# Staging of the r, k and v column tasks in the RWKV column phase

A Trainium2 kernel in Tile, reviewed for correctness before it was run.

## The reference

~~~python
import jax, jax.numpy as jnp
from jax import lax
import numpy as np
D_MODEL = 1024
BATCH = 1
SEQ = 2048
DEPTH = 1
GRID_W = 64
CTX_LEN = 256
D_MIX = D_MODEL
RET_DIM = 64
RET_WIDTH = D_MIX // 2
RET_HEADS = RET_WIDTH // RET_DIM
RWKV_DIM = 64
RWKV_WIDTH = D_MIX - RET_WIDTH
RWKV_HEADS = RWKV_WIDTH // RWKV_DIM
DECAY_LORA = 64
ICLR_LORA = 64
GATE_LORA = 128
CHUNK = 128
CONV_W = 3
N_EXPERTS = 16
EC_CAPACITY = 2
D_EXPERT = D_MODEL
ROPE_BASE = 10000.0
NORM_EPS = 1e-6
RWKV_GN_EPS = 64e-5
RET_COLS = 5 * RET_WIDTH
RWKV_SPLITS = (RWKV_WIDTH, RWKV_WIDTH, RWKV_WIDTH, DECAY_LORA, DECAY_LORA, ICLR_LORA, GATE_LORA, GATE_LORA)
RWKV_COLS = sum(RWKV_SPLITS)
D_IN = RET_COLS + RWKV_COLS
kernel_name = 'hybrid_retention_rwkv7_ecmoe_dit_layer'
def split_cols(u, sizes):
    outs, start = [], 0
    for s in sizes:
        outs.append(u[..., start:start + s])
        start += s
    return outs
def flip(t):
    return jnp.flip(t, axis=1)
def rms_norm(x, g):
    xf = x.astype(jnp.float32)
    y = xf * lax.rsqrt(jnp.mean(xf * xf, axis=-1, keepdims=True) + NORM_EPS)
    return (y * g.astype(jnp.float32)).astype(x.dtype)
def head_rms(y):
    y = y * lax.rsqrt(jnp.mean(y * y, axis=-1, keepdims=True) + NORM_EPS)
    return y.reshape(y.shape[0], y.shape[1], -1)
def depthwise_conv(x, w):
    return lax.conv_general_dilated(x, w[:, None, :].astype(x.dtype), window_strides=(1,), padding='SAME',
                                    dimension_numbers=('NWC', 'WIO', 'NWC'), feature_group_count=x.shape[-1])
def axial_rope(x):
    n_tok, d = x.shape[1], x.shape[-1]
    rows = n_tok // GRID_W
    row = jnp.repeat(jnp.arange(rows, dtype=jnp.float32), GRID_W)
    col = jnp.tile(jnp.arange(GRID_W, dtype=jnp.float32), rows)
    n_freq = d // 4
    freq = ROPE_BASE ** (-jnp.arange(n_freq, dtype=jnp.float32) / n_freq)
    ang = jnp.concatenate([row[:, None] * freq, col[:, None] * freq], axis=-1)[None, :, None, :]
    cos, sin = jnp.cos(ang), jnp.sin(ang)
    x1, x2 = x[..., : d // 2], x[..., d // 2:]
    return jnp.concatenate([x1 * cos - x2 * sin, x2 * cos + x1 * sin], axis=-1)
def retention_scan(q, k, v, log_gamma, s0):
    B, T, H, d = q.shape
    n = T // CHUNK
    to_chunks = lambda t: t.reshape(B, n, CHUNK, H, d).transpose(1, 0, 3, 2, 4)
    idx = jnp.arange(CHUNK, dtype=jnp.float32)
    rel = idx[:, None] - idx[None, :]
    decay_in = jnp.where(rel >= 0, jnp.exp(jnp.maximum(rel, 0.0) * log_gamma[:, None, None]), 0.0)
    q_dec = jnp.exp((idx + 1.0) * log_gamma[:, None])[..., None]
    k_dec = jnp.exp((CHUNK - 1.0 - idx) * log_gamma[:, None])[..., None]
    chunk_dec = jnp.exp(CHUNK * log_gamma)[:, None, None]
    def step(S, inp):
        qc, kc, vc = inp
        scores = jnp.einsum('bhid,bhjd->bhij', qc, kc) * decay_in
        out = jnp.einsum('bhij,bhjd->bhid', scores, vc) + jnp.einsum('bhid,bhde->bhie', qc * q_dec, S)
        S = S * chunk_dec + jnp.einsum('bhjd,bhje->bhde', kc * k_dec, vc)
        return S, out
    S_fin, ys = lax.scan(step, s0, (to_chunks(q), to_chunks(k), to_chunks(v)))
    return ys.transpose(1, 0, 3, 2, 4).reshape(B, T, H, d), S_fin
def retention_group(u, uc, need_ctx):
    def split_heads(t):
        q, k, v, gf, gb = split_cols(t.astype(jnp.float32), (RET_WIDTH,) * 5)
        hd = lambda a: a.reshape(a.shape[0], a.shape[1], RET_HEADS, RET_DIM)
        return hd(q), hd(k) * RET_DIM ** -0.5, hd(v), gf, gb
    q, k, v, gf, gb = split_heads(u)
    qc, kc, vc, gfc, gbc = split_heads(uc)
    q, k = axial_rope(q), axial_rope(k)
    log_gamma = jnp.log1p(-jnp.exp2(-5.0 - jnp.arange(RET_HEADS, dtype=jnp.float32)))
    s0 = jnp.zeros((u.shape[0], RET_HEADS, RET_DIM, RET_DIM), jnp.float32)
    yc_f, sc_f = retention_scan(qc, kc, vc, log_gamma, s0)
    yc_b, sc_b = retention_scan(flip(qc), flip(kc), flip(vc), log_gamma, s0)
    y_f, _ = retention_scan(q, k, v, log_gamma, sc_f)
    y_b, _ = retention_scan(flip(q), flip(k), flip(v), log_gamma, sc_b)
    lat = jax.nn.silu(gf) * head_rms(y_f) + jax.nn.silu(gb) * head_rms(flip(y_b))
    if not need_ctx:
        return lat, None
    ctx_out = jax.nn.silu(gfc) * head_rms(yc_f) + jax.nn.silu(gbc) * head_rms(flip(yc_b))
    return lat, ctx_out
def rwkv_prepare(u, w0, w2, a0, a2, g2, k_k, k_a, r_k):
    u = u.astype(jnp.float32)
    B, T, _ = u.shape
    r, k, v, wl_f, wl_b, al, gl_f, gl_b = split_cols(u, RWKV_SPLITS)
    heads = lambda t: t.reshape(B, T, RWKV_HEADS, RWKV_DIM)
    def decay(wl, w0_d, w2_d):
        w_log = -jax.nn.softplus(-(w0_d + jnp.tanh(wl) @ w2_d)) - 0.5
        return heads(jnp.exp(-jnp.exp(w_log)))
    iclr = jax.nn.sigmoid(a0 + al @ a2)
    kk = heads(k * k_k)
    kk = kk / jnp.maximum(jnp.linalg.norm(kk, axis=-1, keepdims=True), 1e-12)
    k_mod = heads(k * (1.0 + (iclr - 1.0) * k_a))
    r, v = heads(r), heads(v)
    bonus = (jnp.sum(r * k_mod * r_k.reshape(RWKV_HEADS, RWKV_DIM), axis=-1, keepdims=True) * v).reshape(B, T, -1)
    g_f = jax.nn.sigmoid(gl_f) @ g2[0]
    g_b = jax.nn.sigmoid(gl_b) @ g2[1]
    return (r, decay(wl_f, w0[0], w2[0]), decay(wl_b, w0[1], w2[1]), k_mod, v, -kk, kk * heads(iclr), g_f, g_b, bonus)
def rwkv7_scan(r, w, k, v, a, b, s0):
    def step(S, inp):
        r_t, w_t, k_t, v_t, a_t, b_t = inp
        sa = jnp.einsum('bhvk,bhk->bhv', S, a_t)
        S = S * w_t[:, :, None, :] + sa[..., None] * b_t[:, :, None, :] + v_t[..., None] * k_t[:, :, None, :]
        return S, jnp.einsum('bhvk,bhk->bhv', S, r_t)
    xs = tuple(jnp.moveaxis(t, 1, 0) for t in (r, w, k, v, a, b))
    S_fin, ys = lax.scan(step, s0, xs)
    return jnp.moveaxis(ys, 0, 1), S_fin
def rwkv_group_norm(y, w, b):
    mu = jnp.mean(y, axis=-1, keepdims=True)
    var = jnp.mean((y - mu) ** 2, axis=-1, keepdims=True)
    yn = ((y - mu) * lax.rsqrt(var + RWKV_GN_EPS)).reshape(y.shape[0], y.shape[1], -1)
    return yn * w + b
def rwkv_group(rw, rwc, w0, w2, a0, a2, g2, k_k, k_a, r_k, lnx_w, lnx_b, need_ctx):
    r, w_f, w_b, k, v, a, b, g_f, g_b, bonus = rwkv_prepare(rw, w0, w2, a0, a2, g2, k_k, k_a, r_k)
    rc, wc_f, wc_b, kc, vc, ac, bc, gc_f, gc_b, bonus_c = rwkv_prepare(rwc, w0, w2, a0, a2, g2, k_k, k_a, r_k)
    s0 = jnp.zeros((rw.shape[0], RWKV_HEADS, RWKV_DIM, RWKV_DIM), jnp.float32)
    yc_f, sc_f = rwkv7_scan(rc, wc_f, kc, vc, ac, bc, s0)
    yc_b, sc_b = rwkv7_scan(*[flip(t) for t in (rc, wc_b, kc, vc, ac, bc)], s0)
    y_f, _ = rwkv7_scan(r, w_f, k, v, a, b, sc_f)
    y_b, _ = rwkv7_scan(*[flip(t) for t in (r, w_b, k, v, a, b)], sc_b)
    lat = g_f * (rwkv_group_norm(y_f, lnx_w, lnx_b) + bonus) + g_b * (rwkv_group_norm(flip(y_b), lnx_w, lnx_b) + bonus)
    if not need_ctx:
        return lat, None
    ctx_out = (gc_f * (rwkv_group_norm(yc_f, lnx_w, lnx_b) + bonus_c)
               + gc_b * (rwkv_group_norm(flip(yc_b), lnx_w, lnx_b) + bonus_c))
    return lat, ctx_out
def token_mix(h, hc, w_in, conv_w, w0, w2, a0, a2, g2, k_k, k_a, r_k, lnx_w, lnx_b, w_out, need_ctx):
    u, uc = h @ w_in, hc @ w_in
    ret_lat, ret_ctx = retention_group(u[..., :RET_COLS], uc[..., :RET_COLS], need_ctx)
    rw = depthwise_conv(u[..., RET_COLS:], conv_w)
    rwc = depthwise_conv(uc[..., RET_COLS:], conv_w)
    rwkv_lat, rwkv_ctx = rwkv_group(rw, rwc, w0, w2, a0, a2, g2, k_k, k_a, r_k, lnx_w, lnx_b, need_ctx)
    lat = jnp.concatenate([ret_lat, rwkv_lat], axis=-1).astype(h.dtype) @ w_out
    if not need_ctx:
        return lat, None
    ctx_out = jnp.concatenate([ret_ctx, rwkv_ctx], axis=-1).astype(hc.dtype) @ w_out
    return lat, ctx_out
def ec_moe(h, w_router, w_gate, w_up, w_down):
    B, T, D = h.shape
    cap = max(1, EC_CAPACITY * T // N_EXPERTS)
    affinity = jax.nn.softmax((h @ w_router).astype(jnp.float32), axis=-1)
    gate_vals, tok_idx = lax.top_k(jnp.swapaxes(affinity, 1, 2), cap)
    xs = jax.vmap(lambda hb, ib: hb[ib])(h, tok_idx)
    hid = jax.nn.silu(jnp.einsum('becd,edf->becf', xs, w_gate)) * jnp.einsum('becd,edf->becf', xs, w_up)
    ye = jnp.einsum('becf,efd->becd', hid, w_down) * gate_vals[..., None].astype(h.dtype)
    return jax.vmap(lambda yb, ib: jnp.zeros((T, D), yb.dtype).at[ib.reshape(-1)].add(yb.reshape(-1, D)))(ye, tok_idx)
def setup_inputs(seed: int = 0) -> dict:
    key = jax.random.key(seed)
    ks = jax.random.split(key, 24)
    nrm = lambda k, shape, s: s * jax.random.normal(k, shape, jnp.float32)
    L, D, W, E, F = DEPTH, D_MODEL, RWKV_WIDTH, N_EXPERTS, D_EXPERT
    return {
        'x': nrm(ks[0], (BATCH, SEQ, D), 1.0),
        'c': nrm(ks[1], (BATCH, D), 1.0),
        'ctx': nrm(ks[2], (BATCH, CTX_LEN, D), 1.0),
        'c_ctx': nrm(ks[3], (D,), 1.0),
        'w_mod': nrm(ks[4], (L, D, 6 * D), 0.5 * D ** -0.5),
        'b_mod': nrm(ks[5], (L, 6 * D), 0.02),
        'norm_gains': 1.0 + nrm(ks[6], (L, 4, D), 0.1),
        'w_in': nrm(ks[7], (L, D, D_IN), D ** -0.5),
        'rwkv_conv': jnp.array([0.3, 1.0, 0.3], jnp.float32)[None, :, None] + nrm(ks[8], (L, CONV_W, RWKV_COLS), 0.05),
        'rwkv_w0': jnp.linspace(-6.0, -1.0, W, dtype=jnp.float32) + nrm(ks[9], (L, 2, W), 0.1),
        'rwkv_w2': nrm(ks[10], (L, 2, DECAY_LORA, W), 0.5 * DECAY_LORA ** -0.5),
        'rwkv_a0': nrm(ks[11], (L, W), 0.1),
        'rwkv_a2': nrm(ks[12], (L, ICLR_LORA, W), 0.5 * ICLR_LORA ** -0.5),
        'rwkv_g2': nrm(ks[13], (L, 2, GATE_LORA, W), GATE_LORA ** -0.5),
        'rwkv_k_k': 0.85 + nrm(ks[14], (L, W), 0.05),
        'rwkv_k_a': 1.0 + nrm(ks[15], (L, W), 0.05),
        'rwkv_r_k': nrm(ks[16], (L, W), 0.1),
        'rwkv_lnx_w': 1.0 + nrm(ks[17], (L, W), 0.1),
        'rwkv_lnx_b': nrm(ks[18], (L, W), 0.02),
        'w_out': nrm(ks[19], (L, D_MIX, D), D_MIX ** -0.5),
        'w_router': nrm(ks[20], (L, D, E), D ** -0.5),
        'w_gate': nrm(ks[21], (L, E, D, F), D ** -0.5),
        'w_up': nrm(ks[22], (L, E, D, F), D ** -0.5),
        'w_down': nrm(ks[23], (L, E, F, D), F ** -0.5),
    }
def reference(x, c, ctx, c_ctx, w_mod, b_mod, norm_gains, w_in, rwkv_conv, rwkv_w0, rwkv_w2, rwkv_a0, rwkv_a2,
              rwkv_g2, rwkv_k_k, rwkv_k_a, rwkv_r_k, rwkv_lnx_w, rwkv_lnx_b, w_out, w_router, w_gate, w_up, w_down):
    for i in range(DEPTH):
        need_ctx = i < DEPTH - 1
        sh1, sc1, gt1, sh2, sc2, gt2 = jnp.split((jax.nn.silu(c) @ w_mod[i] + b_mod[i])[:, None, :], 6, axis=-1)
        csh1, csc1, cgt1, csh2, csc2, cgt2 = jnp.split(jax.nn.silu(c_ctx) @ w_mod[i] + b_mod[i], 6, axis=-1)
        g_pre_mix, g_post_mix, g_pre_ffn, g_post_ffn = norm_gains[i]
        h = rms_norm(x, g_pre_mix) * (1.0 + sc1) + sh1
        hc = rms_norm(ctx, g_pre_mix) * (1.0 + csc1) + csh1
        mix, mix_c = token_mix(h, hc, w_in[i], rwkv_conv[i], rwkv_w0[i], rwkv_w2[i], rwkv_a0[i], rwkv_a2[i],
                               rwkv_g2[i], rwkv_k_k[i], rwkv_k_a[i], rwkv_r_k[i], rwkv_lnx_w[i], rwkv_lnx_b[i],
                               w_out[i], need_ctx)
        x = x + gt1 * rms_norm(mix, g_post_mix)
        h2 = rms_norm(x, g_pre_ffn) * (1.0 + sc2) + sh2
        x = x + gt2 * rms_norm(ec_moe(h2, w_router[i], w_gate[i], w_up[i], w_down[i]), g_post_ffn)
        if need_ctx:
            ctx = ctx + cgt1 * rms_norm(mix_c, g_post_mix)
            hc2 = rms_norm(ctx, g_pre_ffn) * (1.0 + csc2) + csh2
            ctx = ctx + cgt2 * rms_norm(ec_moe(hc2, w_router[i], w_gate[i], w_up[i], w_down[i]), g_post_ffn)
    return x
_drawn_inputs = setup_inputs
def setup_inputs(seed=0):
    import zlib
    import numpy as np
    out = dict(_drawn_inputs(seed))
    spreads = {}
    factors = {'rwkv_lnx_b': 6.423}
    for name, (base, spread) in spreads.items():
        noise = np.random.default_rng([zlib.crc32(name.encode()), seed]).standard_normal(out[name].shape)
        drawn = base * np.exp(spread * noise) if base else spread * noise
        out[name] = __import__('jax').numpy.asarray(drawn.astype(out[name].dtype))
    for name, factor in factors.items():
        out[name] = (out[name] * factor).astype(out[name].dtype)
    return out
~~~

## The kernel before

This version read memory that it had not written, or went out of bounds:

~~~text
RuntimeError: Attempt to read data for sbuf tensor km_1235 (id: 196) accessed memory that's potentially conflicting with
  - wait_141 (line 221, id: 26)
  - lw_597 (line 365, id: 98)
~~~

Parts that the change does not touch are left out, as marked.

~~~python
from contextlib import ExitStack
import numpy as np
import concourse.bass as bass
import concourse.tile as tile
from concourse import mybir
from concourse._compat import with_exitstack
F32 = mybir.dt.float32
F32R = mybir.dt.float32r
BF16 = mybir.dt.bfloat16
I32 = mybir.dt.int32
AF = mybir.ActivationFunctionType
OP = mybir.AluOpType
AX = mybir.AxisListType
PSUM = bass.MemoryType.PSUM
D = 1024
T = 2048
TC = 256
HD = 64
W = 512
KT = 8
RET = 2560
COLS = 4544
EPS = 1e-6
GN_EPS = 64e-5
DECAY_RATE = float(np.exp(np.float32(-0.5)))
P_CONV, P_W0, P_A0, P_KK, P_KA, P_RK, P_G, P_B = 0, 48, 56, 60, 64, 68, 72, 80
P_N = 96
def constants():
# ... lines 29 to 62 left out
    c["scan"] = np.concatenate([np.tile(m, (2, 1)), np.tile(off, (2, 1)), half], 1).astype(f)
    return c
CONSTS = constants()
# ... lines 66 to 68 left out
def body(ctx: ExitStack, tc, a, out, scratch, stop=None, only=None):
    nc = tc.nc
    g = K()
    consts = ctx.enter_context(tc.tile_pool(name="consts", bufs=1))
    ident = consts.tile([128, 128], F32, name="ident")
# ... lines 74 to 80 left out
    prm = consts.tile([128, P_N], F32, name="prm")
    eps1 = consts.tile([128, 1], F32, name="eps1")
    nc.vector.memset(eps1, EPS)
    NTOK = T + TC
# ... lines 85 to 96 left out
    PARTS = [[(1, 0, 256), (0, 0, 512)], [(0, 512, 512), (0, 1024, 256)], [(0, 1280, 512), (0, 1792, 256)]]
# ... lines 98 to 100 left out
    DONE = object()
    HALOS = {511: 0, 512: 1, 1279: 2, 1280: 3}
    WIDTH = 772
    def columns_phase():
        with ExitStack() as es:
            u = K()
            big = es.enter_context(tc.tile_pool(name="ub", bufs=2))
            one = es.enter_context(tc.tile_pool(name="u1", bufs=1))
            u.wp = es.enter_context(tc.tile_pool(name="uw", bufs=2))
            u.blk = one.tile([128, 128], F32, name="blk")
            nc.sync.dma_start(out=u.blk, in_=a["c_blk"])
            u.centre = one.tile([128, 128], F32, name="centre")
            nc.sync.dma_start(out=u.centre, in_=a["c_centre"])
            u.pps = pps = es.enter_context(tc.tile_pool(name="up", bufs=1, space=PSUM))
            csk = one.tile([128, KT, 2], F32, name="csk")
            u.s1 = s1 = one.tile([128, KT, 2], F32, name="s1")
            u.sh1 = sh1 = one.tile([128, KT, 2], F32, name="sh1")
            halo = one.tile([128, KT, 2, 4], F32R, name="halo")
            u.nk_k = one.tile([128, 4], F32, name="nk_k")
            u.ka1 = one.tile([128, 4], F32, name="ka1")
            wv = w_mod.rearrange("(k p) n -> p k n", p=128)
            pp = ExitStack()
            pool = pp.enter_context(tc.tile_pool(name="pp", bufs=1))
            craw = pool.tile([16, 128], F32, name="craw")
# ... lines 125 to 127 left out
            for j in range(2):
                wm.append(pool.tile([128, KT, 256], F32, name="wm", bufs=2))
                nc.sync.dma_start(out=wm[j], in_=wv[:, :, 256 * j:256 * j + 256])
            raw = pool.tile([128, 128], F32, name="praw")
# ... lines 132 to 146 left out
            def normed(src, n, rows):
                xt = one.tile([128, D], F32, name="hx", bufs=3)
                for r0, ap in rows:
                    nc.sync.dma_start(out=xt[r0:r0 + ap.shape[0], :], in_=ap)
                junk = one.tile([128, D], BF16, name="hjunk")
                ss = one.tile([128, 1], F32, name="hss", bufs=4)
# ... lines 153 to 157 left out
            def turned(tiles, n, k):
                pt = pps.tile([128, 512], F32, name="ht", bufs=2)
# ... lines 160 to 162 left out
            def modulated(src, k, s, hi, lo, m):
                h = one.tile([128, 512], F32, name="hh", bufs=2)
# ... lines 165 to 184 left out
            def new():
                return (big.tile([128, KT, WIDTH], F32R, name="hi"), big.tile([128, KT, WIDTH], F32R, name="lo"))
# ... lines 187 to 211 left out
            zero = one.tile([128, KT, 1], F32, name="zero")
            nc.vector.memset(zero, 0.0)
            pt = pps.tile([128, 512], F32, name="pz", bufs=2)
            turn(pt[:, 0:16], craw, ident[:16, :16])
            cs = pool.tile([128, 16], F32, name="cs")
# ... lines 217 to 220 left out
            wait = pool.tile([128, KT, 768], F32, name="wait")
# ... lines 222 to 228 left out
            pt = pps.tile([128, 512], F32, name="pz", bufs=2)
            for j in range(8):
                if j >= 2:
                    wm.append(pool.tile([128, KT, 256], F32, name="wm", bufs=2))
                    nc.sync.dma_start(out=wm[j], in_=wv[:, :, 256 * j:256 * j + 256])
                ps = pps.tile([128, 258], F32, name="pu", bufs=3)
                for k in range(KT):
                    mm(ps[0:2, 0:256], csk[:, k, :], wm[j][:, k, :], start=(k == 0), stop=(k == KT - 1))
                mrow = pool.tile([2, 256], F32, name="mrow2", bufs=2)
# ... lines 238 to 241 left out
            pr = pps.tile([128, 512], F32, name="pz", bufs=2)
# ... lines 243 to 262 left out
            u.tp = es.enter_context(tc.tile_pool(name="ut", bufs=1))
            u.csk = csk
            lnb = u.tp.tile([128, W], F32, name="lnb")
# ... lines 266 to 284 left out
    MK = 2
    def mod_rows(u, pieces):
        for j in pieces:
            cols = slice(2048 + 256 * j, 2048 + 256 * j + 256)
            acc = u.tp.tile([128, 256], F32, name="macc")
            for k in range(KT):
                if k % MK == 0:
                    wk = u.tp.tile([128, MK, 256], F32, name="mw", bufs=2)
# ... lines 293 to 298 left out
            row = u.tp.tile([1, 256], F32, name="mrow")
            nc.sync.dma_start(out=row, in_=b_mod[:, cols])
            yield
            ps = u.pps.tile([128, 512], F32, name="ht", bufs=2)
# ... lines 303 to 306 left out
    ones1 = consts.tile([128, 1], F32, name="ones1")
    nc.vector.memset(ones1, 1.0)
    def u_cols(u, hi, lo, pieces, prep, rows):
        wp, tp, pps, lnb = u.wp, u.tp, u.pps, u.lnb
        wv = w_in.rearrange("(k p) n -> p k n", p=128)
        NP = len(pieces)
        ntok = sum(p[2] for p in pieces)
        offs = [sum(p[2] for p in pieces[:i]) for i in range(NP)]
        def weights(*cols):
            h = wp.tile([128, KT, 256], F32R, name="whi")
            l = wp.tile([128, KT, 256], F32R, name="wlo")
            n = sum(m for _, m in cols)
            for k in range(0, KT, 2):
                raw = wp.tile([128, 2, 256], F32, name="wraw", bufs=2)
# ... lines 321 to 330 left out
        def conv(w, wc, m, pi, prow, dst):
            h, l = w
            s, t0, n, c0 = pieces[pi]
            for o in range(0, n, 256):
                ps = pps.tile([128, 258], F32, name="pu", bufs=3)
                cs_ = slice(c0 + o, c0 + o + 258)
                for k in range(KT):
                    for j, (x, y) in enumerate(((h, hi), (l, hi), (h, lo))):
                        mm(ps[:m], x[:, k, wc:wc + m], y[:, k, cs_],
                                         start=(k == 0 and j == 0), stop=(k == KT - 1 and j == 2))
                w_ = [prm[:m, P_CONV + 16 * t + prow:P_CONV + 16 * t + prow + 1] for t in range(3)]
                d = dst[:m, o:o + 256]
                t1 = base_p.tile([128, 256], F32, name="cv1", bufs=2)
                nc.scalar.activation(t1[:m], ps[:m, 1:257], AF.Copy, scale=w_[1])
                t2 = base_p.tile([128, 256], F32, name="cv2", bufs=2)
                nc.vector.scalar_tensor_tensor(t2[:m], ps[:m, 0:256], w_[0], t1[:m], op0=OP.mult, op1=OP.add)
                nc.vector.scalar_tensor_tensor(d, ps[:m, 2:258], w_[2], t2[:m], op0=OP.mult, op1=OP.add)
        tasks = []
        def run(task):
            next(task, None)
            settle()
            tasks.append(task)
        def settle():
            for t in list(tasks):
                if next(t, DONE) is DONE:
                    tasks.remove(t)
            next(prep, None)
            next(rows, None)
        def finish():
            while tasks:
                settle()
        iclr = tp.tile([128, 4, 768], F32, name="iclr")
        sub = ExitStack()
        tp = sub.enter_context(tc.tile_pool(name="ul", bufs=1, reuse_waits="tile"))
        lw = tp.tile([128, 2, W], F32, name="lw")
        w2 = a["rwkv_w2"].rearrange("l t r n -> (l t r) n")
        nc.sync.dma_start(out=lw[:, 0, :], in_=w2)
        nc.sync.dma_start(out=lw[0:64, 1, :], in_=a["rwkv_a2"].rearrange("l r n -> (l r) n"))
        g2 = tp.tile([128, 2, W], F32, name="g2")
        nc.sync.dma_start(out=g2, in_=a["rwkv_g2"].rearrange("l t r n -> r (l t) n"))
        def rates(wt, pi, tp):
            s, t0, n, _ = pieces[pi]
            tw = tp.tile([128, 512], F32, name="tw", bufs=2)
            conv(wt, 0, 128, pi, 12, tw)
            nc.scalar.activation(tw[:, :n], tw[:, :n], AF.Tanh)
            al = tp.tile([128, 512], F32, name="al", bufs=2)
            conv(wt, 128, 64, pi, 13, al)
            yield
            for hp in range(4):
                cs_ = slice(128 * hp, 128 * hp + 128)
                for d, dst in enumerate((g.sf, g.sb)):
                    ps = pps.tile([128, 512], F32, name="pz", bufs=2)
                    mm(ps[:, :n], lw[64 * d:64 * d + 64, 0, cs_], tw[64 * d:64 * d + 64, :n], start=True, stop=True)
                    sg = tp.tile([128, 512], F32, name="sg", bufs=3)
                    nc.scalar.activation(sg[:, :n], ps[:, :n], AF.Sigmoid,
                                         bias=prm[:, P_W0 + 4 * d + hp:P_W0 + 4 * d + hp + 1])
                    c = col_of(s, t0)
                    nc.scalar.dma_start(out=dst[hp, :, c:c + n], in_=sg[:, :n])
                ps = pps.tile([128, 512], F32, name="pz", bufs=2)
                mm(ps[:, :n], lw[0:64, 1, cs_], al[0:64, :n], start=True, stop=True)
                nc.scalar.activation(iclr[:, hp, offs[pi]:offs[pi] + n], ps[:, :n], AF.Sigmoid,
                                     bias=prm[:, P_A0 + hp:P_A0 + hp + 1])
                if hp % 2:
                    yield
        def gate(wt, pi, d, tp):
            s, t0, n, _ = pieces[pi]
            sg = tp.tile([128, 512], F32, name="sg", bufs=3)
            conv(wt, 128 * d, 128, pi, 14 + d, sg)
            nc.scalar.activation(sg[:, :n], sg[:, :n], AF.Sigmoid)
            yield
            for j in range(0, n, 128):
                ps = pps.tile([128, 512], F32, name="pz", bufs=2)
                mm(ps, sg[:, j:j + 128], g2[:, d, :], start=True, stop=True)
                gt = tp.tile([128, 512], F32, name="gt", bufs=2)
                nc.scalar.copy(out=gt, in_=ps)
                nc.scalar.dma_start(out=g.g[d, t0 + j:t0 + j + 128, :], in_=gt)
        wt = weights((RET + 1536, 128), (RET + 1664, 64))
        for pi in range(NP):
            run(rates(wt, pi, tp))
        wt = weights((RET + 1728, 256))
        for pi in range(NP):
            for d in range(2 if not pieces[pi][0] else 0):
                run(gate(wt, pi, d, tp))
        finish()
        sub.close()
        sub = ExitStack()
        tp = sub.enter_context(tc.tile_pool(name="uk", bufs=1, reuse_waits="tile"))
        blocks = [(nm, hp) for hp in range(4) for nm in "krv"]
        base = {"r": 0, "k": 512, "v": 1024}
        kms, rks = {}, {}
        def column(wt, j, nm, hp, pi):
            s, t0, n, _ = pieces[pi]
            c = col_of(s, t0)
            at = slice(offs[pi], offs[pi] + n)
            cv = tp.tile([128, 512], F32, name="cv", bufs=3)
            conv(wt, 128 * j, 128, pi, base[nm] // 128 + hp, cv)
            if nm == "k":
                yield from k_piece(u, cv[:, :n], iclr[:, hp, at], kms[hp][:, at], hp, c, n, tp, pps)
            elif nm == "r":
                nc.sync.dma_start(out=g.r[hp, :, c:c + n], in_=cv[:, :n])
                nc.vector.scalar_tensor_tensor(rks[hp][:, at], cv[:, :n], prm[:, P_RK + hp:P_RK + hp + 1],
                                               kms[hp][:, at], op0=OP.mult, op1=OP.mult)
            else:
                yield
                hcols = slice(128 * hp, 128 * hp + 128)
                major = lambda x: x.rearrange("(i p) c -> p i c", p=128)
                ps = pps.tile([128, 4, 128], F32, name="pz", bufs=2)
                for i in range(n // 128):
                    mm(ps[:, i, :], cv[:, 128 * i:128 * i + 128], u.centre, start=True, stop=True)
                vt = tp.tile([128, 4, 128], F32, name="gt", bufs=2)
                nc.scalar.copy(out=vt[:, :n // 128], in_=ps[:, :n // 128])
                nc.scalar.dma_start(out=major(g.v[c:c + n, hcols]), in_=vt[:, :n // 128])
                if s:
                    return
                ps = pps.tile([128, 512], F32, name="pz", bufs=2)
                mm(ps[:, :n], u.blk, rks[hp][:, at], start=True, stop=True)
                nc.vector.tensor_mul(cv[:, :n], ps[:, :n], cv[:, :n])
                yield
                ps = pps.tile([128, 4, 128], F32, name="pz", bufs=2)
                for i in range(n // 128):
                    turn(ps[:, i, :], cv[:, 128 * i:128 * i + 128], ident)
                bt = tp.tile([128, 4, 128], F32, name="gt", bufs=2)
                nc.vector.tensor_add(bt[:, :n // 128], ps[:, :n // 128],
                                     lnb[:, None, hcols].to_broadcast([128, n // 128, 128]))
                nc.scalar.dma_start(out=major(g.bon[c:c + n, hcols]), in_=bt[:, :n // 128])
        for bi in range(0, 12, 2):
            wt = weights(*[(RET + base[nm] + 128 * hp, 128) for nm, hp in blocks[bi:bi + 2]])
            for j in range(2):
                nm, hp = blocks[bi + j]
                if nm == "k":
                    kms[hp] = tp.tile([128, 768], F32, name="km")
                    rks[hp] = tp.tile([128, 768], F32, name="rk")
                for pi in range(NP):
                    if nm != "r" or not pieces[pi][0]:
                        run(column(wt, j, nm, hp, pi))
        finish()
        for _ in prep:
            pass
        sub.close()
    def k_piece(u, k, ic, km, hp, c, n, tp, pps):
        sq = tp.tile([128, 512], F32, name="sq", bufs=2)
        nc.scalar.activation(sq[:, :n], k, AF.Square, scale=prm[:, P_KK + hp:P_KK + hp + 1])
        yield
        ps = pps.tile([128, 512], F32, name="pz", bufs=2)
        mm(ps[:, :n], u.blk, sq[:, :n], start=True, stop=True)
        rn = tp.tile([128, 512], F32, name="rn", bufs=2)
        nc.scalar.activation(rn[:, :n], ps[:, :n], AF.Sqrt)
        nc.vector.tensor_scalar(rn[:, :n], rn[:, :n], 1e-12, None, op0=OP.max)
        nc.vector.reciprocal(rn[:, :n], rn[:, :n])
        nk = tp.tile([128, 512], F32, name="nk", bufs=2)
        nc.vector.scalar_tensor_tensor(nk[:, :n], k, u.nk_k[:, hp:hp + 1], rn[:, :n], op0=OP.mult, op1=OP.mult)
        nc.sync.dma_start(out=g.nkk[hp, :, c:c + n], in_=nk[:, :n])
        b = tp.tile([128, 512], F32, name="b")
        nc.vector.scalar_tensor_tensor(b[:, :n], nk[:, :n], -1.0, ic, op0=OP.mult, op1=OP.mult)
        nc.sync.dma_start(out=g.b[hp, :, c:c + n], in_=b[:, :n])
        t = tp.tile([128, 512], F32, name="sq", bufs=2)
        nc.vector.tensor_scalar(t[:, :n], ic, prm[:, P_KA + hp:P_KA + hp + 1], u.ka1[:, hp:hp + 1],
                                op0=OP.mult, op1=OP.add)
        nc.gpsimd.tensor_mul(km, t[:, :n], k)
        nc.sync.dma_start(out=g.km[hp, :, c:c + n], in_=km)
    if not only:
        columns_phase()
    if stop == "u":
        return
    C = 64
    NB = 256
    g.y = scratch("s_y", [2, T, W])
    SLOTS = 14
    RAWS = 3
    class Ordered:
        def __init__(self, engine):
            self.engine = engine
        def __getattr__(self, name):
            return in_order(getattr(self.engine, name))
    vec, act, pool = Ordered(nc.vector), Ordered(nc.scalar), Ordered(nc.gpsimd)
    def rwkv():
        with ExitStack() as es:
            one = es.enter_context(tc.tile_pool(name="s1", bufs=1))
            pps = es.enter_context(tc.tile_pool(name="sp", bufs=1, space=PSUM))
            sc = one.tile([128, 386], F32, name="scan")
            nc.sync.dma_start(out=sc, in_=a["c_scan"])
            masks = [sc[:, 0:128], sc[:, 128:256]]
            offs = [sc[:, 256:320], sc[:, 320:384]]
            half = sc[:, 384:386]
            start = one.tile([128, 512], BF16, name="start")
            vec.memset(start, 1.0)
            vec.memset(start.rearrange("p (n t) -> p n t", t=C)[:, :, 0:1], 0.0)
            Dn, Dt = (one.tile([128, 16, 64], F32, name=n) for n in ("D", "Dt"))
            nc.gpsimd.memset(Dn, 0.0)
            nc.gpsimd.memset(Dt, 0.0)
            pc = pps.tile([128, 3, 2, 4, C], F32, name="pC", bufs=1)
            held = ExitStack()
            stage = lambda: one.tile([128, 512], F32, name="bkt", bufs=7)
            columns = ret_columns(es, held, stage)
            Z = [None, None]
            H = [slice(0, 64), slice(64, 128)]
            hc = lambda h: slice(64 * h, 64 * h + 64)
            v16 = lambda x: x.rearrange("p (n t) -> p n t", t=C)
            END = object()
            ended = []
            def fill(n):
# ... lines 532 to 539 left out
            class Job:
# ... lines 541 to 544 left out
                def loads(self):
# ... lines 546 to 550 left out
                    self.cum = load((g.sf, g.sb)[d], one.tile([128, 1024], F32, name="cum"))
                    self.ar = one.tile([128, 2, 1024], F32, name="ar", bufs=3)
# ... lines 553 to 555 left out
                def loads_b(self):
                    col = self.col
                    self.bk = one.tile([128, 8, 4, C], F32, name="bk")
# ... lines 559 to 564 left out
                def decays(self):
# ... lines 566 to 571 left out
                    self.e = one.tile([128, 16 * 65], F32, name="e")
# ... lines 573 to 577 left out
                    self.w = one.tile([128, 4, 4], F32, name="w", bufs=3)
# ... lines 579 to 584 left out
                def decays_b(self):
# ... lines 586 to 592 left out
                    self.ab = one.tile([128, 2, 2, 8, C], F32, name="ab")
                    self.rb = {}
                def product(self, m, q):
                    mask = masks[self.d]
                    nz = 1 if self.ctx else 2
                    if not self.ctx:
                        self.rb[m, q] = one.tile([128, 8, C], F32, name="rb", bufs=10)
                    ps = [pps.tile([128, 4, 128], F32, name="pA", bufs=2) for _ in range(2)]
# ... lines 601 to 624 left out
                def inverses(self, j0, j1):
                    ma, dm = self.ma, self.dm
                    for j in range(j0, j1):
                        tmp = one.tile([128, 256], F32, name="dtmp")
# ... lines 629 to 646 left out
                def values(self):
                    self.uv = one.tile([128, 2, 2, W], F32, name="uv", bufs=2)
# ... lines 649 to 654 left out
                def copies_a(self):
                    self.at = one.tile([128, 2, 4, 128], F32, name="at")
                    for m in range(2):
                        ps = pps.tile([128, 4, 128], F32, name="pD", bufs=2)
# ... lines 659 to 661 left out
                def copies_b(self, m, q):
                    t = self.bkt[m, q] = one.tile([128, 512], F32, name="bkt", bufs=7).rearrange("p (s t) -> p s t", s=4)
                    ps = pps.tile([128, 4, 128], F32, name="pD", bufs=2)
# ... lines 665 to 667 left out
                def solve(self):
                    ab, uv = self.ab, self.uv
                    def unit(fn, m):
                        ps = pps.tile([128, 8, C], F32, name="pD", bufs=2)
# ... lines 672 to 676 left out
                    for m in range(2):
                        ps = unit(lambda o, q, h: mm(o, ab[H[1 - q], q, m, h, :], uv[H[1 - q], q, m, hc(h)],
                                                     start=True, stop=True), m)
                        f0[m] = one.tile([128, 8, C], F32, name="f0", bufs=2)
                        act.copy(out=f0[m], in_=ps)
                        yield
                    for m in range(2):
                        ps = unit(lambda o, q, h: mm(o, ab[H[q], q, m, h, :], Dn[H[q], 8 * m + h, :],
                                                     start=True, stop=True), m)
                        qt[m] = one.tile([128, 8, C], F32, name="qt", bufs=2)
                        act.copy(out=qt[m], in_=ps)
                        yield
                    for it in range(3):
                        for m in range(2):
                            if not it:
                                y[m] = one.tile([128, 8, C], F32, name="hy", bufs=2)
# ... lines 693 to 702 left out
                    for m in self.o2:
                        self.pt[m] = one.tile([128, 2, 4, C], F32, name="ptt", bufs=3)
                        for q in range(2):
                            ps = pps.tile([128, 4, 128], F32, name="pD", bufs=2)[:, :, 0:C]
# ... lines 707 to 712 left out
                def chain(self):
# ... lines 714 to 716 left out
                    for m in self.o2:
                        for q in self.o2:
# ... lines 719 to 729 left out
                            if not (self.last and c == (0 if d else 3)):
# ... lines 731 to 734 left out
                                zn = one.tile([128, 4, C], F32, name=f"z{d}", bufs=2)
# ... lines 736 to 743 left out
                            if not self.ctx:
# ... lines 745 to 749 left out
                                if q == self.o2[1]:
                                    yo = one.tile([128, W], F32, name="yo", bufs=2)
# ... lines 752 to 827 left out
    def out_weights(stage):
        pool = later.enter_context(tc.tile_pool(name="ow", bufs=1, side="right", reuse_waits="tile"))
        g.wh, g.wl = (pool.tile([128, KT, D], F32R, name=n) for n in ("woh", "wol"))
# ... lines 831 to 839 left out
    AT_LOAD, AT_DEC, AT_PROD, AT_DIAG, AT_INV, AT_SPREAD = 2, 4, 5, 9, 11, 14
    F_START, F_SLOT, F_CUT, F_END = 6, 7.8, 1, 8
    def ret_columns(es, held, stage):
        wp = held.enter_context(tc.tile_pool(name="rw", bufs=KT, side="right"))
        pool = held.enter_context(tc.tile_pool(name="rp", bufs=2, side="right"))
        pps = es.enter_context(tc.tile_pool(name="rps", bufs=1, space=PSUM))
        wv = w_in.rearrange("(k p) n -> p k n", p=128)
        rs = pool.tile([128, 20], F32, name="rs", bufs=1)
# ... lines 848 to 850 left out
        H = [slice(0, 64), slice(64, 128)]
# ... lines 852 to 854 left out
        def decayed(k):
            kx = pool.tile([128, W], F32, name="rt", bufs=1)
# ... lines 857 to 859 left out
        def states(i, kx, k, v, S):
            ps = pps.tile([128, 2, 4, HD], F32, name="pr", bufs=1)
# ... lines 862 to 864 left out
            f = pool.tile([128, W], F32, name="ru")[:, 0:256]
            act.copy(out=f.rearrange("p (s e) -> p s e", e=HD), in_=ps[:, 0])
            nc.sync.dma_start(out=g.kvf[i], in_=f)
            n = pool.tile([128, 4, HD], F32, name="rsb")
# ... lines 869 to 879 left out
        def weights(raw):
            hi, lo = wp.tile([128, W], F32R, name="rwh"), wp.tile([128, W], F32R, name="rwl")
# ... lines 882 to 884 left out
        def fetch(j, kind, i):
            h = pool.tile([128, 2, KT, 128], F32R, name="rh")
            nc.gpsimd.dma_start(out=h, in_=g.hT[i])
            rope = None
            if kind in "qk" and i < 16:
                rope = pool.tile([128, 128], F32, name="rope")
# ... lines 891 to 896 left out
        for n, (j, kind, i) in enumerate(todo):
# ... lines 898 to 900 left out
            if kind == "v":
                kt = pool.tile([128, W], F32, name="rkt", bufs=1)
                nc.sync.dma_start(out=kt, in_=g.ret[128 * i:128 * i + 128, W:2 * W])
            ps = pps.tile([128, W], F32, name="pr", bufs=1)
            for k in range(KT):
# ... lines 906 to 916 left out
                if j < 4 and 0 <= lead + RAWS < KT:
                    raws.append(raw_weights(j + 1, lead + RAWS, pool.tile([128, W], F32, name="rwr", bufs=RAWS)))
                if kind == "v" and k == 3:
                    kx = decayed(kt)
            u = pool.tile([128, W], F32, name="ru")
            act.activation(u, ps, AF.Silu if kind == "g" else AF.Copy)
            if rope is not None:
                u4 = u.rearrange("p (h z d) -> p h z d", h=8, z=2)
                t = pool.tile([128, W], F32, name="rt", bufs=1)
# ... lines 926 to 942 left out
    NT = T // 128
    late = ctx.enter_context(tc.tile_pool(name="late", bufs=1))
    logits = late.tile([128, NT, 16], F32, name="logits")
    g.acc = scratch("s_acc", [T, D])
    def out_phase():
        with ExitStack() as es:
            one = es.enter_context(tc.tile_pool(name="o1", bufs=1, reuse_waits="tile"))
            two = es.enter_context(tc.tile_pool(name="o2", bufs=2, reuse_waits="tile"))
            pps = es.enter_context(tc.tile_pool(name="op", bufs=1, space=PSUM))
            H = [slice(0, 64), slice(64, 128)]
            hc = lambda h: slice(64 * h, 64 * h + 64)
            ORDER = (4, 5, 6, 7, 0, 1, 2, 3)
            gn_eps = one.tile([128, 1], F32, name="gn_eps")
            nc.vector.memset(gn_eps, GN_EPS)
            cd = one.tile([128, 4], F32, name="cd")
            nc.sync.dma_start(out=cd, in_=a["c_ret_small"][:, 16:20])
            cdec = cd[:, :, None].to_broadcast([128, 4, HD])
            rm = one.tile([128, 2, 2, 4, 128], F32, name="rm")
            qd = one.tile([128, 2, 512], F32, name="qd")
            rows = {n: one.tile([128, D], F32, name="row_" + n) for n in ("gt", "sh2", "sc2")}
            lnw = one.tile([128, W], F32, name="lnw")
            zero = one.tile([128, 256], F32, name="zero")
            nc.vector.memset(zero, 0.0)
            wr = one.tile([128, KT, 16], F32, name="wr")
            wh, wl = g.wh, g.wl
            def gain_rows():
# ... lines 969 to 971 left out
                gain = one.tile([128, D], F32, name="xt")
                nc.sync.dma_start(out=gain, in_=bcast(gains[1:2, :], D))
                vec.tensor_mul(rows["gt"], rows["gt"], gain)
                gain = one.tile([128, D], F32, name="h2")
# ... lines 976 to 981 left out
            def squares(x, n):
                sq = one.tile([128, HD * n], F32, name="sq%d" % n)
                act.activation(sq, x, AF.Square)
                ss = two.tile([128, n], F32, name="ss%d" % n)
# ... lines 986 to 990 left out
            def advance(S, i):
                f = two.tile([128, 4, HD], F32, name="kvf")
                nc.sync.dma_start(out=f.rearrange("p s e -> p (s e)"), in_=g.kvf[i])
                n = one.tile([128, 4, HD], F32, name="Sf", bufs=3)
# ... lines 995 to 997 left out
            Sf = one.tile([128, 4, HD], F32, name="Sf", bufs=3)
            nc.sync.dma_start(out=Sf.rearrange("p s e -> p (s e)"), in_=g.kvf[16])
            Sf = advance(Sf, 17)
            class Chunk:
                def __init__(self, i):
                    self.i, self.r = i, slice(128 * i, 128 * i + 128)
                def turns(self):
                    u = one.tile([128, 2 * W], F32, name="qk")
                    nc.sync.dma_start(out=u, in_=g.ret[self.r, 0:2 * W])
                    self.T = []
                    for j, n in enumerate(("qT", "kT")):
                        ps = pps.tile([128, 4, 128], F32, name="pb", bufs=3)
                        for s in range(4):
                            turn(ps[:, s, :], u[:, W * j + 128 * s:W * j + 128 * s + 128], ident)
                        t = one.tile([128, 4, 128], F32, name=n)
                        act.copy(out=t, in_=ps)
                        self.T.append(t)
                def scores(self):
                    qT, kT = self.T
                    self.qds = two.tile([128, 2, 4, 128], F32, name="qds")
# ... lines 1018 to 1020 left out
                    for hh in range(2):
                        ps = pps.tile([128, 4, 128], F32, name="pb", bufs=3)
                        for s in range(4):
                            mm(ps[:, s, :], kT[H[hh], s, :], qT[H[hh], s, :], start=True, stop=True)
                        self.sm.append(one.tile([128, 2, 4, 128], F32, name="sm", bufs=4))
                        vec.tensor_mul(self.sm[hh], ps[:, None].to_broadcast([128, 2, 4, 128]), rm[:, :, hh])
                def loads(self):
                    r = self.r
                    u = two.tile([128, 3 * W], F32, name="vg")
                    nc.sync.dma_start(out=u, in_=g.ret[r, 2 * W:])
                    Sb = two.tile([128, 4, HD], F32, name="Sb")
                    nc.sync.dma_start(out=Sb.rearrange("p s e -> p (s e)"), in_=g.rb[self.i])
                    ys = two.tile([128, 2, W], F32, name="ys")
                    nc.sync.dma_start(out=ys, in_=g.y[:, r, :].rearrange("d p c -> p d c"))
                    bon = one.tile([128, W], F32, name="bon", bufs=2)
                    nc.sync.dma_start(out=bon, in_=g.bon[r, :])
                    gs = one.tile([128, 2, W], F32, name="gs")
                    nc.sync.dma_start(out=gs, in_=g.g[:, r, :].rearrange("d p c -> p d c"))
                    self.parts = (u, Sb, ys, bon, gs)
                def outputs(self, d, Sf):
                    u, Sb = self.parts[:2]
                    S = Sb if d else Sf
                    py = pps.tile([128, 2, 512], F32, name="py", bufs=1)
# ... lines 1044 to 1053 left out
                    yr = one.tile([128, W], F32, name="yr", bufs=2)
# ... lines 1055 to 1064 left out
                def gates(self):
                    _, _, ys, bon, gs = self.parts
                    both = one.tile([128, W], F32, name="both")
# ... lines 1068 to 1070 left out
                def wkv(self):
                    _, _, ys, bon, gs = self.parts
                    self.lat = one.tile([128, D], F32, name="lat")
# ... lines 1074 to 1082 left out
                def split(self):
                    self.lh = lh = two.tile([128, KT, 128], F32R, name="lh")
                    self.ll = ll = two.tile([128, KT, 128], F32R, name="ll")
                    for j in (1, 0):
                        ps = pps.tile([128, 4, 128], F32, name="pb", bufs=3)
# ... lines 1088 to 1092 left out
                def mix(self):
                    self.pm = []
                    for j in range(2):
                        pm = pps.tile([128, 512], F32, name="pm", bufs=3)
# ... lines 1097 to 1102 left out
                def mixed(self):
                    self.x = one.tile([128, D], F32, name="xt")
                    nc.sync.dma_start(out=self.x, in_=x_d[self.r, :])
                    self.t = one.tile([128, D], F32, name="h2")
                    ss = two.tile([128, 2], F32, name="s1_")
                    for j, pm in enumerate(self.pm):
                        junk = one.tile([128, D], BF16, name="junk")
# ... lines 1110 to 1115 left out
                def norms(self):
# ... lines 1117 to 1120 left out
                    junk = one.tile([128, D], BF16, name="junk")
                    ss = two.tile([128, 1], F32, name="s2_")
# ... lines 1123 to 1131 left out
                def route(self):
                    hT = one.tile([128, KT, 128], F32, name="hT")
                    for j in range(2):
                        ps = pps.tile([128, 4, 128], F32, name="pb", bufs=3)
# ... lines 1136 to 1139 left out
                    pl = pps.tile([128, 16], F32, name="pb", bufs=3)
# ... lines 1141 to 1193 left out
    if only == "o":
        with tc.tile_pool(name="ws", bufs=4) as ws:
            for _ in out_weights(lambda: ws.tile([128, 512], F32, name="bkt")):
# ... lines 1197 to 1207 left out
    E_ = 16
    CAP = 256
    LAST = 4
    def moe_phase():
        with ExitStack() as es:
            keep = es.enter_context(tc.tile_pool(name="mk", bufs=1))
            aux = keep.tile([128, E_, NT, 5], BF16, name="aux")
            pos = keep.tile([128, 2, 128], F32, name="pos")
            slots = keep.tile([128, CAP], BF16, name="slots")
            take = weights(es)
            with tc.tile_pool(name="tk", bufs=1) as one, tc.tile_pool(name="tkp", bufs=1, space=PSUM) as pps:
                top = one.tile([128, 257], F32, name="top")
                nc.sync.dma_start(out=top, in_=a["c_top"])
                same, before, part = top[:, 0:128], top[:, 128:256], top[:, 256:257]
                ex = one.tile([128, NT, E_], F32, name="ex")
                red = one.tile([128, NT], F32, name="red")
# ... lines 1224 to 1230 left out
                row = one.tile([16, T], F32, name="row")
                for j in range(4):
                    ps = pps.tile([16, 4, 128], F32, name="pr", bufs=2)
# ... lines 1234 to 1236 left out
                G = one.tile([128, 256], F32, name="G")
                nc.sync.dma_start(out=G, in_=row.rearrange("p (s t) -> p s t", s=8))
                first = [take(nc.gpsimd, load=in_order(nc.sync.dma_start)) for _ in range(5)]
                rest = one.tile([128, E_, NT], F32, name="rest")
# ... lines 1241 to 1250 left out
                thr = one.tile([128, 1], I32, name="thr")
                nc.vector.memset(thr, 0)
                bits = one.tile([128, 3], I32, name="bits")
                for i in range(3):
                    nc.vector.memset(bits[:, i:i + 1], (i + 1) << 28)
                for bit in range(28, -1, -2):
                    tr = one.tile([128, 3], I32, name="trial", bufs=2)
                    nc.vector.tensor_tensor(tr, bits, thr.to_broadcast([128, 3]), op=OP.bitwise_or)
                    cnt = one.tile([128, 3], F32, name="cnt", bufs=2)
                    for i in range(3):
                        junk = one.tile([128, 256], BF16, name="tjunk", bufs=3)
                        nc.vector.tensor_scalar(junk, G, tr[:, i:i + 1].bitcast(F32), 0.0, op0=OP.is_ge, op1=OP.add,
                                                accum_out=cnt[:, i:i + 1])
                    ps = pps.tile([128, 3], F32, name="pc", bufs=2)
# ... lines 1265 to 1267 left out
                    ok = one.tile([128, 3], I32, name="ok", bufs=2)
# ... lines 1269 to 1272 left out
                gt = one.tile([128, 256], F32, name="gt")
                eq = one.tile([128, 256], F32, name="eq")
                n = one.tile([128, 2], F32, name="n")
                nc.vector.tensor_scalar(gt, G, th, 0.0, op0=OP.is_gt, op1=OP.add, accum_out=n[:, 0:1])
                nc.vector.tensor_scalar(eq, G, th, 0.0, op0=OP.is_equal, op1=OP.add, accum_out=n[:, 1:2])
                ps = pps.tile([128, 2], F32, name="pc", bufs=2)
                nc.tensor.matmul(ps[:, 0:1], same, n[:, 0:1], start=True, stop=True)
                nc.tensor.matmul(ps[:, 1:2], before, n[:, 1:2], start=True, stop=True)
                need = one.tile([128, 1], F32, name="need")
                nc.vector.tensor_scalar(need, ps[:, 0:1], -1.0, float(CAP), op0=OP.mult, op1=OP.add)
                nc.vector.tensor_sub(need, need, ps[:, 1:2])
                ones = one.tile([128, 256], F32, name="tones")
                nc.vector.memset(ones, 1.0)
                cum = one.tile([128, 256], F32, name="tcum")
# ... lines 1287 to 1292 left out
                ps = pps.tile([128, 2], F32, name="pc", bufs=2)
                nc.tensor.matmul(ps[:, 0:1], before, cum[:, 255:256], start=True, stop=True)
                offs = one.tile([128, 1], F32, name="offs")
                nc.vector.tensor_copy(offs, ps[:, 0:1])
                nc.vector.scalar_tensor_tensor(sel, cum, offs, sel, op0=OP.add, op1=OP.mult)
                for j in range(2):
                    ps = pps.tile([128, 128], F32, name="pr", bufs=2)
# ... lines 1300 to 1302 left out
    def weights(es):
        wp = es.enter_context(tc.tile_pool(name="ew", bufs=3))
        hp_ = es.enter_context(tc.tile_pool(name="eh", bufs=5))
# ... lines 1306 to 1316 left out
        def take(engine, load=nc.sync.dma_start):
            src, n = next(left)
            v = lambda x: x.rearrange("p (a b) -> p a b", a=n)
            raw = wp.tile([128, 2048], F32, name="ewr")
            load(out=v(raw), in_=src)
            h = hp_.tile([128, 2048], F32R, name="ewh")
            l = hp_.tile([128, 2048], F32R, name="ewl")
# ... lines 1324 to 1329 left out
    def experts(es, aux, pos, slots, first, take):
        two = es.enter_context(tc.tile_pool(name="e2", bufs=2))
        pps = es.enter_context(tc.tile_pool(name="ep", bufs=1, space=PSUM))
        split = lambda: first.pop(0) if first else take(nc.vector)
        def marks(e):
            oh = two.tile([128, NT, CAP], BF16, name="oh", bufs=1)
# ... lines 1336 to 1339 left out
        def gather(ap, idx, name):
            x = two.tile([128, D], F32, name=name, bufs=3 if name[0] == "f" else 2)
# ... lines 1342 to 1347 left out
        def chosen():
            st = K()
            st.idx, st.gate, st.x = [], [], []
            st.hi = two.tile([128, KT, CAP], F32R, name="xh")
            st.lo = two.tile([128, KT, CAP], F32R, name="xl")
            return st
        def choose(st, e, oh, j):
            ps = pps.tile([128, 256], F32, name="pg", bufs=2)
            for i in range(NT):
                mm(ps[:, 0:5], oh[:, i, 128 * j:128 * j + 128], aux[:, e, i, :], start=(i == 0), stop=(i == NT - 1))
            p5 = two.tile([128, 5], F32, name="p5")
            nc.vector.tensor_copy(p5, ps[:, 0:5])
            idx = two.tile([128, 1], I32, name=f"idx{j}")
            nc.vector.scalar_tensor_tensor(idx, p5[:, 1:2], 128.0, p5[:, 0:1], op0=OP.mult, op1=OP.add)
            st.x.append(gather(g.h2, idx, "xr"))
            gate = two.tile([128, 1], F32, name=f"gate{j}")
# ... lines 1364 to 1367 left out
        def turned(st, j, *ks):
            for k in ks:
                ps = pps.tile([128, 2, 128], F32, name="pg", bufs=2)
# ... lines 1371 to 1378 left out
        gt2 = two.tile([128, D], F32, name="gt2", bufs=1)
        nc.sync.dma_start(out=gt2, in_=bcast(g.mod[3:4, :], D))
        def normed(y, x, engine):
            junk = two.tile([128, D], BF16, name="fj", bufs=1)
            ss = two.tile([128, 1], F32, name="fs")
# ... lines 1384 to 1389 left out
        def whole(more):
# ... lines 1391 to 1397 left out
            if more and left:
                i = left.pop(0)
                r = slice(128 * i, 128 * i + 128)
                y, x = (two.tile([128, D], F32, name=n, bufs=3) for n in ("fy", "fx"))
# ... lines 1402 to 1410 left out
        for e in range(E_):
            late = e >= E_ - LAST
            nxt = chosen() if e + 1 < E_ else None
            hh = two.tile([128, KT, CAP], F32R, name="hh", bufs=1)
            hl = two.tile([128, KT, CAP], F32R, name="hl", bufs=1)
            for j in range(4):
                wg, wu = split(), split()
                for i in range(2):
                    fs = slice(128 * i, 128 * i + 128)
                    pg = pps.tile([128, CAP], F32, name="pg", bufs=2)
                    for k in range(KT):
                        passes(pg, [w[:, k, fs] for w in wg], (st.hi[:, k, :], st.lo[:, k, :]), k == 0, k == KT - 1)
                    sg = two.tile([128, CAP], F32, name="sg")
                    nc.scalar.activation(sg, pg, AF.Silu)
                    pu = pps.tile([128, CAP], F32, name="pu", bufs=2)
# ... lines 1426 to 1437 left out
            po = [pps.tile([128, 512], F32, name=f"po{i}", bufs=1) for i in range(4)]
# ... lines 1439 to 1453 left out
            for t in range(2):
                y = old[t] if late else two.tile([128, D], F32, name="fy", bufs=3)
# ... lines 1456 to 1468 left out
            if not e:
                gpf = two.tile([128, D], F32, name="fy", bufs=3)
# ... lines 1471 to 1474 left out
INS = ["x", "c", "ctx", "c_ctx", "w_mod", "b_mod", "norm_gains", "w_in", "rwkv_conv", "rwkv_w0", "rwkv_w2", "rwkv_a0",
       "rwkv_a2", "rwkv_g2", "rwkv_k_k", "rwkv_k_a", "rwkv_r_k", "rwkv_lnx_w", "rwkv_lnx_b", "w_out", "w_router",
       "w_gate", "w_up", "w_down"]
_OUTS = [((1, 2048, 1024), 'float32')]
def kernel(**inputs):
# ... lines 1480 to 1483 left out
    for name in INS:
        arr = np.ascontiguousarray(inputs[name])
        arrays[f"in_{name}_dram"] = arr
        args[name] = nc.dram_tensor(f"in_{name}_dram", arr.shape, mybir.dt.from_np(arr.dtype),
                                    kind="ExternalInput").ap()
    for name, arr in CONSTS.items():
        arrays[f"const_{name}_dram"] = arr
        args["c_" + name] = nc.dram_tensor(f"const_{name}_dram", arr.shape, mybir.dt.from_np(arr.dtype),
                                           kind="ExternalInput").ap()
    shape, dtype = _OUTS[0]
    out = nc.dram_tensor("out_0_dram", shape, mybir.dt.from_np(np.dtype(dtype)), kind="ExternalOutput").ap()
# ... lines 1495 to 1500 left out
~~~

## The change

The column phase projects and convolves the k, r and v columns of each head pair as generators that `run` and `settle` interleave, so that the convolution of one block overlaps the tail of the one before. The r block multiplies r by r_k and by the modified key, held in `kms[hp]`, to prepare the bonus term in `rks[hp]`. The change splits the r task in two: the convolution and the store of r come first, and the product is traced one `settle` later. By then the k task before it has produced its keys.

~~~diff
--- before.py
+++ after.py
@@ -427,8 +427,9 @@
             if nm == "k":
                 yield from k_piece(u, cv[:, :n], iclr[:, hp, at], kms[hp][:, at], hp, c, n, tp, pps)
             elif nm == "r":
                 nc.sync.dma_start(out=g.r[hp, :, c:c + n], in_=cv[:, :n])
+                yield
                 nc.vector.scalar_tensor_tensor(rks[hp][:, at], cv[:, :n], prm[:, P_RK + hp:P_RK + hp + 1],
                                                kms[hp][:, at], op0=OP.mult, op1=OP.mult)
             else:
                 yield
~~~

## The check

The check is the build for the chip, then a run in the instruction-level simulator with its race detector on. The run must end, and the outputs must be finite and agree with the reference within bounds. The ways it can end:

A. it passes
B. a data race: two accesses to the same memory (SBUF, PSUM or DRAM) that nothing orders, a PSUM bank conflict among them
C. a semaphore race: a wait that different increments can meet, or an increment or clear that is not ordered with a wait and can change what the wait sees
D. deadlock or hang: instructions wait on each other for ever, whether the build finds the cycle, the simulator stops, or the run times out
E. NaN or inf turns up in an output or on the way
F. wrong values: finite, but they differ from the reference by more than the check allows
G. a read of memory that was never written or still holds another tile's data, or an access out of bounds
H. the build refuses the kernel: no space, an operand or instruction that the hardware rules do not allow, or a check of the builder such as low-precision accumulation
I. the chip stops the program with an error

## The review, before the run

**The task order decides this change.** `run` does `next(task, None)`, then `settle()` over the older tasks, and only then `tasks.append(task)`. A new task's first step is therefore traced before the pending second step of the task ahead of it.

**Before the change, part 0.** `PARTS[0]` is `(1, 0, 256), (0, 0, 512)`, and r skips the context piece.
- `run(k0)` traces the convolution and `sq`.
- `run(k1)` does the same, and its `settle` finishes k0, so `km[0:256]` is written.
- `run(r1)` then read `kms[hp][:, 256:768]` in its first step, while k1 was still suspended at the `yield` in `k_piece`.

That is a read of never-written columns. It matches the message, which names the earlier tiles `wait` and `lw`.

**After the change, part 0.** `run(r1)` stops after the store of r. Its `settle` finishes k1, and `nc.gpsimd.tensor_mul(km, t[:, :n], k)` covers 256:768. `run(v0)` then settles r1, which reads `km` and writes `rks[:, 256:768]`. v1 reads it through `mm(ps[:, :n], u.blk, rks[hp][:, at]...)` in the `settle` of the next head's `run(k0)`. The context v returns at `if s:` before it reads `rks`, whose columns 0:256 are never written in this part.

**After the change, parts 1 and 2.** The order is k0, k1, r0, r1, v0, v1.
- k1 finishes in `run(r0)`.
- r0's product is traced in `run(r1)`, and r1's in `run(v0)`.
- v0 reads `rks[at0]` in `run(v1)`, and v1 reads its columns one run later.

Each read follows its write in code order, so Tile has a RAW edge for it, across GpSimd to VectorE for `km` and VectorE to TensorE for `rks`.

**`cv`, bufs=3, now lives longer for r.** Number the runs: k0=1, k1=2, r0=3, r1=4, v0=5, v1=6, next k0=7, next k1=8.
- Last uses fall in run 2 (k0), 3 (k1), 4 (r0), 5 (r1), 7 (v0) and 8 (v1).
- The first write of `cv` in run n needs one of three slots. The tile from run n−3 is finished by run n−1 in every case, v included (5 to 7 against run 8).
- The peak is three live tiles, at runs 7 and 8. It comes from v, so the extra r residence does not raise it.

In part 0 the order k0, k1, r1, v0, v1 is looser. No slot cycle appears.

**`km` and `rk`, bufs=1.** The next head's `km` is first written in its `run(k1)`, and the previous head's last read was in its own `run(v0)`. The next `rk` is first written one run after that head's first r run, and the old `rk` was last read in the next head's `run(k0)`. Both are safe.

**`sq`, bufs=2.** k0's first `sq` is consumed by the matmul before its `t` (same tag) is written, while k1's occupies the other slot. This is unchanged.

**The r store and the later product** both only read `cv`. The slot is released after both accessors.

**PSUM.** The visible tags are `ht` 2, `pz` 2 and `pu` 3, one bank each, so seven of the eight banks. r uses only `pu` in its convolution, and the new step touches no PSUM.

**End of part.** `finish()` drains `tasks` before `sub.close()`. The last block is v, so the number of `settle` calls, and with it the pacing of `prep` and `rows`, is unchanged.

**Shapes and numerics.** `at` spans `offs[pi]` to `offs[pi]+n` within 768. `r * r_k * k_mod`, summed by `blk` and multiplied by the uncentred v, is the reference's `bonus`. The centred v goes only to `g.v`, because `centre` writes to PSUM and not to `cv`.

**Least trusted.** The earlier run stopped in the first part, so the rest of the `column` pipeline and the later phases were not shown to run in this form. The v tail is the likeliest place for a second fault: `vt` and `bt` share `gt` (bufs=2), and `tensor_mul` writes `cv` in place. There the centre matmuls precede the in-place write, and the stores from `gt` hold its slots until they finish. The earlier build went through, and the change adds no allocation.

Chances: A 0.86, B 0.03, C 0.005, D 0.03, E 0.01, F 0.03, G 0.025, H 0.005, I 0.005

Forecast: A

## The result

The version passed the check.

## Why

**What the two runs decide.** The version before stopped on a read of `km_1235` over bytes that had belonged to `wait_141` and `lw_597`. The version after differs only by one `yield` in the r branch of `column`, and it passes. The fault therefore lay in when the r product was traced relative to the writes of `km`. The message does not name the reading instruction or the trip; those follow from counting.

**`km`, the place that failed.** `run` traces `next(task, None)`, then `settle()` over older tasks, then `tasks.append(task)`. `PARTS[0]` is `(1, 0, 256), (0, 0, 512)`, and r skips the first piece, so the order for one head is k0, k1, r1, v0, v1.
- k0's second step is traced in `run(k1)` and writes `km[0:256]`.
- k1's second step is traced in the `settle` of `run(r1)` and writes `km[256:768]` with `nc.gpsimd.tensor_mul(km, t[:, :n], k)`.
- Before, r1's first step in that same `run(r1)` already read `kms[hp][:, 256:768]`, ahead of the write.
- Now r1's product is traced in the `settle` of `run(v0)`, one run after the write. Tile can order VectorE's read behind GpSimd's write.

In parts 1 and 2 r has two pieces. k1 finishes in `run(r0)`, before `run(r1)`, and k0 finishes in `run(k1)`, before `run(r0)`. By this count the old code was already in order there; only part 0 was exposed.

**`rks`, which moved later with the product.** In part 0 it is written in `run(v0)`. v1 reads it through `mm(ps[:, :n], u.blk, rks[hp][:, at]...)` in the next head's `run(k0)`, or in `finish()` for the last head. In parts 1 and 2, r0 writes in `run(r1)` and r1 in `run(v0)`, while v0 reads in `run(v1)` and v1 one run later. The context v leaves at `if s:` and never reads the unwritten columns 0:256.

**`cv`, bufs=3, which r now holds one run longer.** Part 0, with k0=1, k1=2, r1=3, v0=4, v1=5, next k0=6, next k1=7: last uses fall in runs 2, 3, 4, 5 and 7 for the first five.
- Run 6 needs the slot of run 3, finished in run 4.
- Run 7 needs the slot of run 4, finished in run 5.
- Run 8 needs the slot of run 5, finished in run 7.

In parts 1 and 2 the tightest claims are run 8 against the tile of run 5, finished in run 7, and run 9 against the tile of run 6, finished in run 8. The three-tile peak comes from v.

**One slot each for `km` and `rk`.** The next head's `km` is first written in its `run(k1)`; the old one is last read in the old head's `run(v0)`. The old `rk` is last read in the next `run(k0)`, before any new product.

**Small slips (not run).**
- The `yield` placed after the product would leave the part 0 read in `run(r1)`'s first step, ahead of k1's write, as before.
- With `cv` at two slots, the next head's k0 in run 7 of parts 1 and 2 would claim the slot of v0, whose `turn` is traced later in the same run.

**Not settled.** No run isolates a single part, head or slot count. The pass says nothing of how near the error is to the bound.

## On a chip

`AF.Sqrt` in `k_piece` is evaluated from the chip's own activation tables. The Trainium skill's page "ScalarE: Activation LUTs" gives sqrt a loose generation budget and advises measuring it. No chip run is shown.

## The review in hindsight

The review was right. The deciding step was its opening one: "A new task's first step is therefore traced before the pending second step of the task ahead of it." From that it found the old read of columns 256:768 in `run(r1)`, matched it to the tool message, and showed that the new step lands in `run(v0)`, after k1's write.

It also followed the consequences of the later product: `rks` towards v1's matmul, the longer life of `cv`, and the single slots of `km` and `rk`.

One place was thinner than the rest. For `cv` in part 0 it wrote that the order "is looser" and gave no numbers, though part 0 is where the earlier run had failed. Counting runs 6 to 8 confirms that the last use of each claimed slot is traced before the new tile, but there too v1 is held until run 7 and three tiles are live. It also did not say that the old code was already in order for parts 1 and 2, which explains why dropping the context piece for r exposed the read.

## What to carry to other kernels

When generators are interleaved by a driver, write down the trace order of every step from the driver's own lines, and do so separately for trips where a branch skips a piece. A read of a tile that another task fills must be traced after that task's writing step; here one skipped piece moved the read ahead of the write. After delaying a step, recount the slots of every tile it keeps alive and check that the readers of its output still come later.
